# A change to a kernel

A Trainium2 kernel in raw Bass. Each change is traced through the code before it is run; then its result is given, and at the end why.

## The inputs

From the reference program:

~~~python
D_MODEL = 1024
BATCH = 1
SEQ = 1024
DEPTH = 2
DEC_BATCH = 8
DEC_SEQ = 4
PAST_LEN = 2048
PAGE_SIZE = 128
N_MIXERS = 2
N_MLA_LAYERS = (DEPTH + 1) // 2
N_RWKV_LAYERS = DEPTH // 2
N_META = 16
D_FF = 4 * D_MODEL
RMS_EPS = 1e-6
NEG_INF = -1e30
MLA_HEADS = 8
QK_NOPE = 128
QK_ROPE = 64
V_HEAD = 128
Q_LORA = 3 * D_MODEL // 8
KV_LORA = D_MODEL // 4
ROPE_THETA = 10000.0
ATTN_SCALE = (QK_NOPE + QK_ROPE) ** -0.5
Q_BLOCK = 128
RWKV_HEAD = 64
RWKV_HEADS = D_MODEL // RWKV_HEAD
DECAY_LORA = 64
AAA_LORA = 64
GATE_LORA = 128
GN_EPS = 64e-5
kernel_name = 'mla_rwkv7_hybrid_step'
~~~

The reference program's inputs, by name, type and shape:

~~~text
x_prompt: float32 [1, 1024, 1024]
x_sample: float32 [8, 4, 1024]
cache_kv_latent: float32 [1, 160, 128, 256]
cache_k_rope: float32 [1, 160, 128, 64]
state_wkv: float32 [1, 8, 16, 64, 64]
state_shift: float32 [1, 8, 1024]
page_table: int32 [8, 16]
meta_tokens: float32 [16, 1024]
norm_mix: float32 [2, 1024]
norm_ffn: float32 [2, 1024]
norm_final: float32 [1024]
mla_w_qkv_a: float32 [1, 1024, 704]
mla_q_a_norm: float32 [1, 384]
mla_kv_a_norm: float32 [1, 256]
mla_w_q_b: float32 [1, 384, 1536]
mla_w_kv_b: float32 [1, 256, 2048]
mla_w_o: float32 [1, 1024, 1024]
rwkv_mu: float32 [1, 6, 1024]
rwkv_w_r: float32 [1, 1024, 1024]
rwkv_w_k: float32 [1, 1024, 1024]
rwkv_w_v: float32 [1, 1024, 1024]
rwkv_w_o: float32 [1, 1024, 1024]
rwkv_decay_w0: float32 [1, 1024]
rwkv_decay_w1: float32 [1, 1024, 64]
rwkv_decay_w2: float32 [1, 64, 1024]
rwkv_a_w0: float32 [1, 1024]
rwkv_a_w1: float32 [1, 1024, 64]
rwkv_a_w2: float32 [1, 64, 1024]
rwkv_g_w1: float32 [1, 1024, 128]
rwkv_g_w2: float32 [1, 128, 1024]
rwkv_k_k: float32 [1, 1024]
rwkv_k_a: float32 [1, 1024]
rwkv_r_k: float32 [1, 16, 64]
rwkv_ln_w: float32 [1, 1024]
rwkv_ln_b: float32 [1, 1024]
ffn_w_up: float32 [2, 1024, 4096]
ffn_w_down: float32 [2, 4096, 1024]
~~~

## The kernel

This version passes the check below. Parts that the changes do not touch are left out, as marked.

~~~python
from contextlib import ExitStack
import concourse.bass as bass
from concourse import mybir
F32 = mybir.dt.float32
F32R = mybir.dt.float32r
I32 = mybir.dt.int32
ALU = mybir.AluOpType
ACT = mybir.ActivationFunctionType
AX = mybir.AxisListType.X
P = 128
D = 1024
KT = D // P
# ... lines 13 to 19 left out
TAIL = T - 8 * P
# ... lines 21 to 111 left out
    def add(self, ins, by=1):
# ... lines 113 to 119 left out
        self.eng, self.banks, self.filled, self.drained = eng, banks, Tally(filled), drained
    def bank(self, free=False, ahead=0):
        n = self.filled.n + ahead
        if n >= len(self.banks) and not free:
            self.eng.wait_ge(self.drained, self.filled.value(len(self.banks) - 1 - ahead))
        return self.banks[n % len(self.banks)]
    def done(self, ins):
        self.filled.add(ins)
# ... lines 128 to 132 left out
    def wait(self, eng, chunk, n=None):
# ... lines 134 to 139 left out
        self.eng, self.banks, self.filled, self.drained = eng, banks, filled, Tally(drained)
    def bank(self):
        self.eng.wait_ge(self.filled, self.drained.value(-1))
        return self.banks[self.drained.n % len(self.banks)]
# ... lines 144 to 146 left out
    def do(self, ins, tally=None):
        self.last = self.order if tally is None else tally
        self.last.add(ins)
    def settle(self):
        self.eng.wait_ge(self.last.sem, self.last.value())
def program(nc, A, O):
    ctx = ExitStack()
    with ctx:
# ... lines 155 to 158 left out
        bank = ctx.enter_context(nc.psum_tensor("bank", [P, 8, 512], F32))
# ... lines 160 to 164 left out
        hT = sb("hT", [P, KT, T])
# ... lines 166 to 180 left out
        def tiles_of(layer, at):
            fb = exact(f"fb{layer}", at["fb"], 2, KT, TH)
            lo = {"11": fb[:, 0, 0:4, :], "21": fb[:, 0, 4:8, :], "T3": fb[:, 1, 0:4, :], "22": fb[:, 1, 4:8, :]}
            for name in ("T1", "T2", "T4"):
                lo[name] = exact(f"lo{name}_{layer}", at[name], 4, TH)
            hi = {name: exact(f"hi{name}_{layer}", first, 4, TH) for name, first in at["hi"].items()}
            wlo = {name: exact(f"wlo{name}_{layer}", at["w"][2 * n + 1], 4, P) for n, (name, _) in enumerate(SEVEN)}
            whi = {name: exact(f"whi{name}_{layer}", at["w"][2 * n], 4, P) for n, (name, _) in enumerate(SEVEN)}
            w2lo = {name: exact(f"wlo{name}_2{layer}", at["w_2"][2 * n + 1], 4, P) for n, (name, _) in enumerate(SEVEN)}
            w2hi = {name: exact(f"whi{name}_2{layer}", at["w_2"][2 * n], 4, P) for n, (name, _) in enumerate(SEVEN)}
            t_lo, t_hi = [[{name: exact(f"{part}{s}{name}_{layer}", at[part][s][n], 2, TS) for n, (_, name) in enumerate(SEVEN)}
                           for s in range(2)] for part in ("t_lo", "t_hi")]
            dn_hi, dn_lo = [[exact(f"{part}{layer}_{k}", first, D) for k, first in enumerate(at[part])] for part in ("dn_hi", "dn_lo")]
            u_hi, u_lo = [[exact(f"{part}{layer}_{p}", first, 4, PIECES[p][1]) for p, first in enumerate(at[part])] for part in ("u_hi", "u_lo")]
# ... lines 195 to 243 left out
        token_rows = [c_in(D) for _ in range(8)]
# ... lines 245 to 260 left out
        scale_diag = [of_tokens(w) for _, w in PIECES]
# ... lines 262 to 290 left out
        cT = [n4(3, 512) for _ in range(2)]
# ... lines 292 to 297 left out
        past = [m3(NPG, KVL + ROPE) for _ in range(3)]
# ... lines 299 to 305 left out
        class Feed:
            def __init__(self, at, tiles):
# ... lines 308 to 315 left out
                self.wlo32 = [{name: tile(at[w][2 * n + 1], 4, P) for n, (name, _) in enumerate(SEVEN)} for w in ("w", "w_2")]
                self.raw = tile(at["raw"], KT, FG)
                self.halves = [tile(at[raw], 4, 2, 2 * P) for raw in ("raw", "raw_2")]
                self.t32 = [{name: tile(at["t_lo"][s][n], 2, TS) for n, (_, name) in enumerate(SEVEN)} for s in range(2)]
# ... lines 320 to 325 left out
                self.first_sums = {"S3": t1[:, :, TS:TS + P], "S1": t1[:, :, TS + P:TS + 2 * P]} if at is FEED_AT[0] else {}
# ... lines 327 to 329 left out
                self.raw_u = [tile(first, 4, w) for first, (_, w) in zip(at["u_lo"], PIECES)]
# ... lines 331 to 337 left out
        def raw_block(f, name, half=None):
# ... lines 339 to 353 left out
        w_raw = [g(KT, 256) for _ in range(2)]
        g(2 * KT * 256)
        w_mu = g(KT, P)
        stage = [g(NT * 256) for _ in range(2)]
# ... lines 358 to 363 left out
        AR = [zx(8, 2, P)]
        Bt, Kt, rate = [zx(8, P) for _ in range(3)]
# ... lines 366 to 370 left out
        rc, kc, sw, pinc, pinv, cum, kk, kx = [q(8, P) for _ in range(8)]
# ... lines 372 to 380 left out
        lnw, lnb = q(D), q(D)
# ... lines 382 to 387 left out
        Sm, S = q(8, P), q(8, P)
# ... lines 389 to 393 left out
        Btok = q(D)
# ... lines 395 to 399 left out
        Ktok = q(D)
# ... lines 401 to 408 left out
        MA = [ma_0, hx[:, 2048:4096]]
# ... lines 410 to 456 left out
        mark = {}
        in_s, rows_s, zero_s = sem("tables_loaded"), sem("rows_loaded"), sem("zeroed")
# ... lines 459 to 468 left out
        page_s = [[sem(f"pages_loaded{i}_{n}") for n in range(4)] for i in range(3)]
# ... lines 470 to 508 left out
        coef_b, y_b, zt_b = Beat(sem("bonus_factors")), Beat(sem("outputs_ready")), Beat(sem("z_turned"))
# ... lines 510 to 516 left out
        ka_b, e32_b, x4_b, x5_b, xt_b, kf_b = [Beat(sem("key_factor_rest"))] + [Beat(sem(n), k) for n, k in (("blocks_of_32", 2), ("spread_16", 2), ("spread_32", 2), ("spread_turned", 2), ("key_factors", 1))]
# ... lines 518 to 544 left out
        def _(pe):
# ... lines 546 to 555 left out
            def turn(out, src, rows):
                return pe.transpose(out, src, ident[0:rows, 0:rows])
# ... lines 558 to 571 left out
            def sums_at(layer, q, ks, b):
                if q < 3 or ks == (0, 4):
                    folded(f"squares{layer}_{q}")
# ... lines 575 to 610 left out
            def turn_tiles(tiles):
                for t in tiles:
                    w = P if t < 8 else TAIL
                    pe.wait_ge(tile_s[t], 32 if t == 0 else 16 if t < 3 else 48 if t < 6 else 64)
                    for half, ring in enumerate((ra, rv)):
                        b = ring.bank()
                        for k in range(4):
                            ins = turn(b[:, k * w:(k + 1) * w], token_rows[t][0:w, (4 * half + k) * P:(4 * half + k + 1) * P], w)
# ... lines 619 to 669 left out
            for k in range(KT):
                ins = turn(b[:, k * NROW:(k + 1) * NROW], rows_in[0:NROW, k * P:(k + 1) * P], NROW)
# ... lines 672 to 704 left out
            def latent_tiles(tiles):
                for t in tiles:
                    w = QT if t < NQ else ND
                    b = ra.bank()
                    for k in range(2):
                        turn(b[0:w, k * P:(k + 1) * P], ckv[:, k, t * QT:t * QT + w], P)
                    ra.done(turn(b[0:w, KVL:KVL + ROPE], kfull[0:ROPE, t * QT:t * QT + w], ROPE))
# ... lines 712 to 744 left out
            def project(hh, p, when):
# ... lines 746 to 748 left out
                mark["projected"][when, hh, p] = rv.filled.n
            def two_heads(last):
                when = "last" if last else "loop"
                for hh in range(2):
                    b = ra.bank()
                    for k in range(2):
                        ins = turn(b[:, k * P:(k + 1) * P], wkv[:, k, hh * 256:hh * 256 + NOPE], P)
# ... lines 756 to 785 left out
                    def turn_probs(n_):
# ... lines 787 to 789 left out
                        for j in range(0, q + 1, 4):
                            n = min(4, q + 1 - j)
                            b = ra.bank()
                            for t in range(n):
                                ins = turn(b[0:QT, t * QT:(t + 1) * QT], probs[n_ % 3][0:QT, (j + t) * QT:(j + t + 1) * QT], QT)
# ... lines 795 to 805 left out
                    for n in range(NQ + 3):
                        if n < NQ:
                            scores(Q_ORDER[n])
                        elif hh == 0:
                            project(1, n - NQ, when)
                        elif not last:
                            if n == NQ:
                                raw_queries()
                            elif n == NQ + 1:
                                rotated(1)
                                project(0, 0, when)
                            else:
                                project(0, 1, when)
                                project(0, 2, when)
# ... lines 820 to 852 left out
            def turn_pages(n, piece):
# ... lines 854 to 856 left out
                for k, d in enumerate(depth):
                    b = ra.bank()
                    for g in range(4):
                        ins = turn(b[0:d, g * P:(g + 1) * P], past[par][:, 4 * piece + g, k * P:k * P + d], P)
# ... lines 861 to 880 left out
            def turn_probs(n):
                pe.wait_ge(exp_s, prob_t.n + n + 1)
                b = ra.bank()
                for piece in range(4):
                    ins = turn(b[:, piece * P:(piece + 1) * P], sd[n % 2][:, piece * P:(piece + 1) * P], P)
                ra.done(ins)
                b = ra.bank()
                ra.done(turn(b[0:ND, 0:ND], sd[n % 2][0:ND, 512:512 + ND], ND))
# ... lines 889 to 1096 left out
            for half in range(2):
                b = ra.bank()
                for k in range(4):
                    ins = turn(b[0:9, k * P:(k + 1) * P], nT[:, 4 * half + k, NP - 1:T:DS], P)
# ... lines 1101 to 1118 left out
            def key_sums(c, w):
                sq_b.wait(pe, c)
                rv.done(sums_by_head(rv.bank(), w))
# ... lines 1122 to 1140 left out
            def before_half(c, ar, d):
                b_b.wait(pe, c)
                on_halves(Bt, range(4 * d, 4 * d + 4), lambda rows, ct: ar[rows, ct, 0, :], P)
# ... lines 1144 to 1186 left out
            def first_chunk(blk, p):
# ... lines 1188 to 1191 left out
                if (blk, p) == (2, 0):
                    key_sums(0, P)
# ... lines 1194 to 1197 left out
            big(2, True, first_chunk)
            meet(pe, here)
            mark["chunks_a"], mark["chunks_v"] = ra.filled.n, rv.filled.n
            def turn_b_k(c, w):
                bk_b.wait(pe, c)
                for src in (Bt, Kt):
                    for half in range(2):
                        b = ra.bank()
# ... lines 1206 to 1211 stand in the diff
            def turn_bonus(w, summed_at):
                apart(a_drained, ra.filled.value(ra.filled.n - summed_at))
                b = ra.bank(free=ra.filled.n - summed_at <= 3)
                ra.done(turn(b[0:w, 0:P], bonus_rows[:, 0:w], P))
            def keep_busy(ring):
                b = ring.bank()
                mm(b[:, 0:2 * P], ident, table[:, 0:2 * P], True, True)
            def gates(c, w):
# ... lines 1220 to 1223 left out
            def turn_z(c, w, out):
                z_b.wait(pe, c)
                for half in range(2):
                    b = ra.bank()
                    for k in range(4):
                        ct = 4 * half + k
                        ins = turn(b[:, k * w:(k + 1) * w], out[0:w, ct * P:(ct + 1) * P], w)
# ... lines 1231 to 1242 left out
            def before_half_tail(ar, d):
                b_b.wait(pe, 8)
                tail_halves(Bt, range(4 * d, 4 * d + 4), lambda rows, ct: ar[rows, ct, 0:1, 0:TAIL], 1)
            def b_with_r(d, ar):
                on_halves(Bt, range(4 * d, 4 * d + 4), lambda rows, ct: ar[rows, ct, 1, :], P)
            def k_with_both(d, n, ar):
                on_halves(Kt, range(4 * d + 2 * n, 4 * d + 2 * n + 2),
                          lambda rows, ct: ar[rows, ct, :, :].rearrange("p a w -> p (a w)"), 2 * P)
            def narrow(ring, drained):
                apart(ring.drained, ring.filled.value(min(ring.filled.n - drained, 3)))
# ... lines 1253 to 1270 stand in the diff
                        ins = mm(b[rows, j * 32:(j + 1) * 32], W4[rows, j * 64:(j + 1) * 64], XD[rows, h * 32:(h + 1) * 32], True, True)
                rv.done(ins)
            def level_32(c, d, ma, filler):
                apart(x5_b.sem, c * x5_b.per + d + 1)
                b = narrow(ra, ra.filled.n - 3)
                for j in range(8):
                    for rows, cols in diagonal(8 * d + j):
                        ins = mm(b[rows, j * 64:(j + 1) * 64], ma[rows, cols], X5[rows, j * 64:(j + 1) * 64], True, True)
                ra.done(ins)
                w5_at = ra.filled.n
                filler()
                xt_b.wait(pe, c, d + 1)
                keep_busy(ra)
                b = narrow(ra, w5_at)
                for j in range(8):
                    for rows, cols in diagonal(j):
                        ins = mm(b[rows, j * 64:(j + 1) * 64], W5[rows, j * 64:(j + 1) * 64], XT[rows, cols], True, True)
                ra.done(ins)
            def level_64(d, ma, fillers):
                crossed_at = ra.filled.n
                fillers[2]()
                keep_busy(ra)
                b = narrow(ra, crossed_at)
                for j in range(8):
                    ins = turn(b[0:64, j * 64:(j + 1) * 64], XT[0:64, j * P:j * P + 64], 64)
                ra.done(ins)
                turned_at = ra.filled.n
                fillers[0]()
                keep_busy(ra)
                b = narrow(ra, turned_at)
                for j in range(8):
                    h = 8 * d + j
                    ins = mm(b[64:P, j * 64:(j + 1) * 64], ma[0:64, h * P + 64:(h + 1) * P], XW6[0:64, j * 64:(j + 1) * 64], True, True)
                ra.done(ins)
                w6_at = ra.filled.n
                fillers[1]()
                b = narrow(ra, w6_at)
                for j in range(8):
                    ins = mm(b[0:64, j * 64:(j + 1) * 64], XW6[64:P, j * 64:(j + 1) * 64], XT[64:P, j * P + 64:(j + 1) * P], True, True)
                ra.done(ins)
            def chunk(c, par, nth, finish=True, prepare=True, wn=P):
                ar, v, ma = AR[par], vt[par], MA[par]
                def first_sums(d):
                    s_b.wait(pe, c)
                    b = ra.bank()
                    for k in range(4):
                        mm(b[:, k * P:(k + 1) * P], ar[:, 4 * d + k, 0, :], Sm[:, 4 * d + k, :], k == 0, False, True)
                    for j in range(8):
                        h = 8 * d + j
                        ins = mm(b[:, j * RN:(j + 1) * RN], NR[:, j * 2 * P:j * 2 * P + P],
                                 v[:, h * RN:(h + 1) * RN], False, j == 7, True)
                    ra.done(ins)
                def finals(d, taken, stated):
                    keep_busy(ra)
# ... lines 1325 to 1334 left out
                    for k in range(4):
                        ct = 4 * d + k
                        mm(b[:, k * P:(k + 1) * P], Btok[:, ct * P:(ct + 1) * P], SA[:, k * P:(k + 1) * P], True, False)
                        ins = mm(b[:, k * P:(k + 1) * P], Ktok[:, ct * P:(ct + 1) * P], v[:, ct * P:(ct + 1) * P], False, True)
# ... lines 1339 to 1345 left out
                        mm(b[:, j * RN:(j + 1) * RN], RR[:, j * P:(j + 1) * P], SA[:, j * RN:(j + 1) * RN], False, False, True)
                        ins = mm(b[:, j * RN:(j + 1) * RN], NR[:, j * 2 * P + P:j * 2 * P + 2 * P], v[:, h * RN:(h + 1) * RN],
                                 False, j == 7, True)
                    ra.done(ins)
                def nothing():
                    pass
                def when(flag, f):
# ... lines 1353 to 1374 stand in the diff
                    for _ in range(4):
                        keep_busy(ra)
                def before(d):
                    if wn == TAIL:
                        before_half_tail(AR[1 - par], d)
                    else:
                        before_half(c + 1, AR[1 - par], d)
                level_32(c, 1, ma, when(prepare, lambda: before(0)))
                level_64(1, ma, [nothing, lambda: first_sums(1), when(prepare, lambda: before(1))])
                finals(1, when(finish, lambda: turn_z(c - 1, P, Y[1 - par])), nothing)
            chunk(0, 0, 0, finish=False)
# ... lines 1386 to 1388 left out
            chunk(7, 1, 3, wn=TAIL)
# ... lines 1390 to 1395 left out
            tail_halves(Bt, range(8), lambda rows, ct: ar[rows, ct, 1:2, 0:w], 1)
            bk_b.wait(pe, c)
            for d in range(2):
                tail_halves(Kt, range(4 * d, 4 * d + 4), lambda rows, ct: ar[rows, ct, :, 0:w], 2)
            mark["tail_masked"] = rv.filled.n
            bonus_sums(c, w)
            bonus_at = ra.filled.n
            turn_b_k(c, w)
            mark["tail_tokens"] = ra.filled.n
            turn_bonus(w, bonus_at)
            def turn_state(state):
                b = ra.bank()
                for m in range(4):
                    ins = turn(b[:, m * P:(m + 1) * P], state[:, 2 * m:2 * m + 2, :], P)
# ... lines 1410 to 1463 left out
            def change(n):
                b = rv.bank()
                for ct in range(8):
                    for z, rows in enumerate(halves_of):
                        cols = slice((2 * ct + z) * RN, (2 * ct + z + 1) * RN)
                        out = b[rows, turned_at_ct(ct) * RN:(turned_at_ct(ct) + 1) * RN]
                        if n == 0:
                            mm(out, Btok[0:NMETA, cols], SA_tail[0:NMETA, cols], True, False)
                            ins = mm(out, Ktok[0:NMETA, cols], v[0:NMETA, cols], False, True)
# ... lines 1473 to 1510 left out
            def turn_out(t):
                w = P if t < 8 else TAIL
                for half, ring in enumerate((ra, rv)):
                    b = ring.bank()
                    for k in range(4):
                        ins = turn(b[0:w, k * P:(k + 1) * P], hT[:, 4 * half + k, t * P:t * P + w], P)
# ... lines 1517 to 1532 left out
        def _(sp):
# ... lines 1534 to 1783 left out
            load(lnb, A["rwkv_ln_b"][0].partition_broadcast(P), mixw_t)
# ... lines 1785 to 1825 left out
            by_sample(keys_4, 0, Btok)
            by_sample(keys_4, DS, Ktok)
# ... lines 1828 to 1837 left out
            for t in range(NT):
# ... lines 1839 to 1841 left out
                elif t < 8:
# ... lines 1843 to 1848 left out
        def _(pool):
# ... lines 1850 to 1858 left out
            pool.memset(token_sq, 1.0).then_inc(zero_s, 1)
            pool.memset(rows_in[0:NROW, :], 0.0).then_inc(zero_s, 1)
# ... lines 1861 to 1875 left out
            for _ in range(2):
                meet(pool, here)
            def feed(layer):
                f = space[layer]
                def sums(out, a, b, op):
                    return pool.tensor_tensor(out, a, b, op)
                def fourth(c, half, last_use):
# ... lines 1883 to 1885 left out
                    sums(shaped(lo32["S4"], half), raw_block(f, "A12", half), shaped(s2t, half), ALU.subtract).then_inc(sum_b[layer].sem, 1)
                    wh_b[layer].wait(pool, c, 7)
                    sum_b[layer].wait(pool, c, 4)
                    sums(lo["S4"][:, :, :], lo32["S4"], hi["S4"][:, :, :].bitcast(F32), ALU.subtract).then_inc(wl_b[layer].sem, 1)
                def prepared(c, half, last_use):
                    hi, lo, lo32 = weight_tiles(f, half)
                    def split(name, src, rounded, view=lambda t: t):
                        wh_b[layer].wait(pool, c, rounded)
                        sums(view(lo[name][:, :, :]), src, view(hi[name][:, :, :]).bitcast(F32), ALU.subtract).then_inc(wl_b[layer].sem, 1)
# ... lines 1895 to 1898 left out
                    sums(shaped(lo32["S3"], half), raw_block(f, "A11", half), raw_block(f, "A21", half), ALU.subtract).then_inc(sum_b[layer].sem, 1)
# ... lines 1900 to 1902 left out
                    sums(shaped(lo32["S1"], half), raw_block(f, "A21", half), raw_block(f, "A22", half), ALU.add).then_inc(sum_b[layer].sem, 1)
                    sum_b[layer].wait(pool, c, 2)
                    sums(shaped(s2t, half), shaped(lo32["S1"], half), raw_block(f, "A11", half), ALU.subtract).then_inc(sum_b[layer].sem, 1)
# ... lines 1906 to 1917 left out
                def fold_quarter(q, ks=(0, KT)):
                    fold(f"squares{layer}_{q}", f.sq_of[q][ks], ks[1])
                def first_sums():
                    raw_loaded(pool, 0, 0, None, "A11")
                    sums(f.first_sums["S3"], raw_block(f, "A11"), raw_block(f, "A21"), ALU.subtract).then_inc(sum_b[0].sem, 1)
                    raw_loaded(pool, 0, 0, None, "A22")
                    sums(f.first_sums["S1"], raw_block(f, "A21"), raw_block(f, "A22"), ALU.add).then_inc(sum_b[0].sem, 1)
                    sum_b[0].wait(pool, 0, 2)
                    sums(s2t, f.first_sums["S1"], raw_block(f, "A11"), ALU.subtract).then_inc(sum_b[0].sem, 1)
                def first_splits():
                    hi, lo, _ = weight_tiles(f, None)
                    order = ["A11", "S3", "S2", "S1", "A12", "A22"]
                    for name in ("A11", "S2", "S3", "S1", "A12", "A22"):
                        src = s2t if name == "S2" else f.first_sums[name] if name in f.first_sums else raw_block(f, name)
                        wh_b[0].wait(pool, 0, order.index(name) + 1)
                        sums(lo[name][:, :, :], src, hi[name][:, :, :].bitcast(F32), ALU.subtract).then_inc(wl_b[0].sem, 1)
# ... lines 1934 to 1938 left out
                else:
                    first_sums()
# ... lines 1941 to 1995 left out
            def bonus(c, w):
                bk_b.wait(pool, c)
                lane.do(pool.tensor_tensor(kx[:, :, 0:w], kx[:, :, 0:w], rc[:, :, 0:w], ALU.mult))
                lane.settle()
                lane.do(pool.tensor_tensor(kx[:, :, 0:w], kx[:, :, 0:w], wide(R_RK, w), ALU.mult), bonus_b.tally)
            def bonus_terms(c, par, w, out):
                coef_b.wait(pool, c)
# ... lines 2003 to 2016 stand in the diff
                zt_b.wait(pool, c)
                pool.dma_start(z_d[:, :, bass.ds(c * P, P)], zbuf).then_inc(z_out.sem, 16)
            def chunk(c, par, finish=True, prepare=True, wn=P):
                if finish:
                    low_b.wait(pool, c)
                    bonus(c, P)
                if prepare:
                    scale_keys(c + 1, wn)
                if finish:
                    y_b.wait(pool, c - 1)
                    bonus_terms(c - 1, 1 - par, P, vt[1 - par])
                if finish:
                    group_norm(c - 1, P, Y[1 - par], vt[1 - par])
                if wn == TAIL:
                    sums_before(c + 1, wn)
                    pool.memset(XT_tail, 0.0).then_inc(zero_s, 1)
                if prepare:
                    decay_r(c + 1, 1 - par, wn)
                if wn == TAIL:
                    bonus(c + 1, wn)
                if finish:
                    store_z(c - 1)
            split_weights(0)
            for n in range(12):
# ... lines 2041 to 2046 left out
                if n == 11:
                    bonus(0, P)
# ... lines 2049 to 2055 left out
            ins.then_inc(zero_s, 1)
            chunk(0, 0, finish=False)
# ... lines 2058 to 2060 left out
            chunk(7, 1, wn=TAIL)
# ... lines 2062 to 2081 left out
        def _(act):
# ... lines 2083 to 2086 left out
            def take(dst, rows, cols, view=None):
                b = ring.bank()[0:rows, 0:cols]
                lane.do(act.copy(dst, b if view is None else view(b)), ring.drained)
# ... lines 2090 to 2101 left out
            def take_tiles(tiles):
                for t in tiles:
                    w = P if t < 8 else TAIL
                    take(hT[:, 0:4, t * P:t * P + w], P, 4 * w, lambda b: b.rearrange("p (k w) -> p k w", k=4))
# ... lines 2106 to 2129 left out
            def scales_out(p):
                at, w = PIECES[p]
                take(std[:, at:at + w], P, w)
# ... lines 2133 to 2143 left out
            act.wait_ge(zero_s, 2)
# ... lines 2145 to 2190 left out
            for t in range(4):
                take(ctok[0:QT, t, :], QT, KVL + ROPE)
            latent_deviations(3, 2)
            for t in range(4, NQ + 1):
                w = QT if t < NQ else ND
                take(ctok[0:w, t, :] if t < NQ else ctok_new[0:w, :], w, KVL + ROPE)
            meet(act, here)
            exp_t, qpe_t = Tally(exp_s), Tally(turned_s)
            def round_projected(hh, p, when, i=0):
                at, w = PIECES[p]
                for n, dst in ((mark["projected"][when, hh, p] - 1, q_hi), (mark["projected"][when, hh, p], k_hi)):
# ... lines 2202 to 2209 left out
            def two_heads(i, last):
                when, at = ("last", 0) if last else ("loop", i)
                for hh in range(2):
                    take(wukT, P, 2 * P)
# ... lines 2214 to 2219 left out
                    def turn(n_):
                        q = Q_ORDER[n_]
                        for j in range(0, q + 1, 4):
                            n = min(4, q + 1 - j)
                            take(pT[n_ // 2 % 2][0:QT, j:j + n, q % 2, :], QT, n * QT, lambda b: b.rearrange("p (j w) -> p j w", j=n))
                    for n, q in enumerate(Q_ORDER):
                        if n in ROWS_AT:
                            first = 4 * ROWS_AT.index(n)
                            rows = min(4, NQ - first)
                            take(vtok[0:QT, first * VH:(first + rows) * VH], QT, rows * VH)
                        if n == 3:
                            take_sample_queries()
                        if n >= 2:
                            turn(n - 2)
# ... lines 2234 to 2237 left out
                    if hh == 0:
                        round_projected(1, 0, when, at)
                    turn(NQ - 2)
                    if hh == 0:
                        round_projected(1, 1, when, at)
                    elif not last:
                        round_rotated()
                        round_projected(0, 0, when, at)
                    turn(NQ - 1)
                    if hh == 0:
                        round_projected(1, 2, when, at)
                    elif not last:
                        round_projected(0, 1, when, at)
                        round_projected(0, 2, when, at)
                    act.wait_ge(out_s, out_n)
                    low = min(Q_ORDER[NQ - 2:])
                    take(oT[:, bass.ds(i * 2 + hh, 1), low * QT:(low + 2) * QT], P, 2 * QT, lambda b: b.rearrange("p (a w) -> p a w", a=1))
# ... lines 2255 to 2267 left out
            def pages_out(piece):
                for k, d in enumerate((P, P, ROPE)):
                    take(cT[piece % 2][0:d, k, :], d, 512)
# ... lines 2271 to 2277 left out
            def probs_out():
                take(pTd[:, :, :], P, 512, lambda b: b.rearrange("p (n r) -> p n r", n=4))
                take(pTn[0:ND, :], ND, ND)
            def outputs_out(n):
                take(olT[:, :, :, n, :], P, 2 * ND, lambda b: b.rearrange("p (k h q) -> p k h q", k=2, h=H))
# ... lines 2283 to 2298 left out
            def feed(layer):
# ... lines 2300 to 2318 left out
                def round_weights(c, name, last_use, half=None):
                    hi, lo, lo32 = weight_tiles(f, half)
                    i = [n for n, _ in SEVEN].index(name)
# ... lines 2322 to 2326 left out
                    else:
                        sum_b[layer].wait(act, c, summed)
                        src = s2t if name == "S2" else lo32[name]
                        if layer == 0 and isinstance(c, int) and c == 0 and name in f.first_sums:
                            src = f.first_sums[name]
# ... lines 2332 to 2531 left out
            for half in range(2):
                take(shift_out[:, half * 512:(half + 1) * 512], 9, 512)
# ... lines 2534 to 2567 left out
            def diagonals(c, ma):
                m_b.wait(act, c)
                for i in range(4):
                    rows = slice(32 * i, 32 * i + 32)
                    act.activation(DD[rows, :].rearrange("p (h w) -> p h w", h=RH),
                                   ma[rows, :].rearrange("p (h w) -> p h w", h=RH)[:, :, 32 * i:32 * i + 32], ACT.Copy, scale=-1.0)
# ... lines 2574 to 2578 left out
                signal(act.drain(), diag_b)
            def spread_tail():
                low_b.wait(act, 8)
                act.wait_ge(zero_s, 4)
                act.copy(heads(XT_tail, TAIL, RH)[0:32, :, 0:32], heads(XD, 32, RH)[0:32])
                act.copy(heads(XT_tail, TAIL, RH)[32:TAIL, :, 32:TAIL], heads(XD, 32, RH)[32:TAIL, :, 0:16])
                act.drain().then_inc(xt_tail_s, 1)
            def tokens(w):
# ... lines 2587 to 2592 stand in the diff
                take(coef[par][0:w, 0:RH].rearrange("p (j g z) -> p g j z", j=2, g=4), w, P,
                     lambda b: b.rearrange("p (g n) -> p g n", g=4)[:, :, 0:4].rearrange("p g (j z) -> p g j z", j=2))
                signal(act.drain(), coef_b)
            def quadrants(dst, w, src):
                for i in range(4):
                    rows = slice(32 * i, 32 * i + 32)
                    at = 32 * i % w
                    ins = act.copy(heads(dst, w)[rows, :, at:at + 32], heads(src, 32)[rows, :, :])
# ... lines 2601 to 2608 left out
            def spread_16(c, d):
                low_b.wait(act, c)
                if not isinstance(c, int) or c > 0 or d > 0:
                    e32_b.wait(act, c, d)
                signal(pair_blocks(X4, XE[:, d * 256:(d + 1) * 256]), x4_b)
            def spread_32(c, d):
                e32_b.wait(act, c, d + 1)
                signal(pair_blocks(X5[:, 0:512], XE32), x5_b)
                signal(quadrants(XT, P, XD32), xt_b)
            def take_w_32():
                b = ring.bank()
                for rows in (32, 96):
                    ins = act.activation(heads(W5[:, 0:512], 64)[rows:rows + 32, :, 0:32], heads(b[:, :], 64)[rows:rows + 32, :, 0:32], ACT.Copy, scale=-1.0)
                lane.do(ins, ring.drained)
            def take_x_32():
                b = ring.bank()
                for rows in (0, 64):
                    ins = act.copy(heads(XT, P)[rows:rows + 32, :, rows + 32:rows + 64], heads(b[:, :], 64)[rows:rows + 32, :, 32:64])
                lane.do(ins, ring.drained)
            def take_turned():
                take(XW6[0:64, :], 64, 512)
            def take_w_64():
                b = ring.bank()
                lane.do(act.activation(XW6[64:P, :], b[64:P, :], ACT.Copy, scale=-1.0), ring.drained)
# ... lines 2633 to 2651 left out
                var_b.wait(act, c)
                signal(act.activation(var[0:w, :], var[0:w, :], ACT.Sqrt, bias=eps[0:w, 1:2], scale=1.0 / RN), ystd_b)
            def take_z(dst, w):
                for half in range(2):
                    take(dst[:, 4 * half:4 * half + 4, :], P, 4 * w, lambda b: b.rearrange("p (k w) -> p k w", k=4))
            def z_to_store(c):
                if not isinstance(c, int) or c > 0:
                    z_out.wait(act, c - 1)
# ... lines 2660 to 2684 stand in the diff
                    both_rates(c + 1, wn)
                spread_16(c, 1)
                if prepare:
                    decays(c + 1, wn, wn == TAIL)
                take(Y[par][:, 0:512], P, 512)
                if wn == TAIL:
                    decays_before(c + 1, wn)
                if prepare:
                    key_factors(c + 1, wn)
                spread_32(c, 1)
                take_w_32()
                take_x_32()
                take_turned()
                if wn == TAIL:
                    diagonals_tail()
                elif prepare:
                    diagonals(c + 1, MA[1 - par])
                take_w_64()
                take(P1, P, 512)
                take_x_64()
# ... lines 2705 to 2716 stand in the diff
                    lora_columns(0, P)
                    both_rates(0, P)
                if (n, p) == (9, 1):
                    square_keys(0, P)
                if (n, p) == (9, 2):
                    decays(0, P)
                if (n, p) == (10, 0):
                    norms(0, P)
# ... lines 2725 to 2728 left out
            for n in range(12):
# ... lines 2730 to 2735 left out
                for p, (at, w) in enumerate(PIECES):
                    if m == 2:
                        for tiles in [(3 * p, 3 * p + 1), (3 * p + 2,)] if p < 2 else [(6, 7), (8,)]:
                            rows = P if tiles[0] < 8 else TAIL
                            take(stage[par][0:rows, tiles[0] * 256:(tiles[-1] + 1) * 256], rows, 256 * len(tiles))
                    else:
                        for m_ in range(2):
                            take(stage[par][:, m_ * T + at:m_ * T + at + w], P, w)
# ... lines 2744 to 2751 left out
                    round_mixed(2, 2)
                if n == 3:
                    for p, (at, w) in enumerate(PIECES):
                        b = ring.bank()
                        lane.do(act.activation(gate[:, at:at + w], b[:, 0:w], ACT.Sigmoid), ring.drained)
                        if p > 0:
                            round_mixed(1, p - 1)
# ... lines 2759 to 2764 stand in the diff
            chunk(0, 0, finish=False)
            for c in range(1, 7):
                chunk(c, c % 2)
            chunk(7, 1, wn=TAIL)
            gate_columns(7, P)
            bonus_out(TAIL)
            tokens(TAIL)
            bonus_factors(0, TAIL)
            squares(7, P, Y[1])
            for n in STATE_ORDER:
                take(states[n], P, 512, lambda b: b.rearrange("p (k n) -> p k n", n=RN))
# ... lines 2776 to 2778 left out
            for half in range(2):
                take(FT[:, 4 * half:4 * half + 4], P, 8 * TAIL, lambda b: b.rearrange("p (k a t) -> p k a t", k=4, a=2))
            take_z(zT[:, :, 7 * P:8 * P], P)
            signal(act.drain(), zt_b)
            for dst in (P1_tail, SA_tail, Y[0]):
                for half in range(2):
                    (negated if dst is SA_tail else take)(dst[0:TAIL, half * 512:(half + 1) * 512], TAIL, 512)
            signal(act.drain(), y_b)
            def new_out(n):
                take(state_0 if n == 0 else states[n - 1], P, 512, lambda b: b.rearrange("p (k n) -> p k n", n=RN))
# ... lines 2789 to 2813 left out
        def _(dve):
# ... lines 2815 to 2818 left out
            def take(dst, rows, cols, view=None):
                b = ring.bank()[0:rows, 0:cols]
                lane.do(dve.tensor_copy(dst, b if view is None else view(b)), ring.drained)
# ... lines 2822 to 2841 left out
            def take_tiles(tiles):
                for t in tiles:
                    w = P if t < 8 else TAIL
                    take(hT[:, 4:8, t * P:t * P + w], P, 4 * w, lambda b: b.rearrange("p (k w) -> p k w", k=4))
            take_tiles(range(0, 3))
            take(prm[:, :, :], P, KT * NROW, lambda b: b.rearrange("p (k r) -> p k r", k=KT))
# ... lines 2848 to 2927 left out
            def take_raw_queries():
                for at, w in PIECES:
                    take(qraw[:, at:at + w], P, w)
# ... lines 2931 to 2948 left out
            def two_heads(i, last):
                for hh in range(2):
# ... lines 2951 to 2977 left out
                    for n in range(NQ + 3):
# ... lines 2979 to 2984 left out
                        elif n >= NQ and not last:
                            if n == NQ:
                                take_raw_queries()
                            elif n == NQ + 1:
# ... lines 2989 to 2995 left out
                        if 4 <= n < NQ + 2 and n % 2 == 0:
# ... lines 2997 to 2999 left out
                            take(oT[:, bass.ds(i * 2 + hh, 1), low * QT:(low + 2) * QT], P, 2 * QT,
# ... lines 3001 to 3024 left out
            def scores_out(n):
                st = dstat[:, n % 2]
                take(sd[n % 2][:, 0:512], P, 512)
# ... lines 3028 to 3065 left out
            for h in range(H):
                take(oT[:, h, NP:T], P, ND)
# ... lines 3068 to 3384 left out
            def sums(c, w, last=False):
                t = slice(0, w)
                sw_b.wait(dve, c)
                if last:
                    for k in range(8):
                        ins = dve.tensor_tensor_scan(cum[:, k, t], mix("tail_restart"), sw[:, k, t], 0.0, ALU.mult, ALU.add)
                    signal(ins, cum_b)
                    lane.settle()
                else:
                    lane.do(dve.tensor_tensor_scan(flat(cum, P), mix("restart"), flat(sw, P), 0.0, ALU.mult, ALU.add))
                    lane.settle()
                    lane.do(dve.tensor_copy(mid[:, 0:8].unsqueeze(2), cum[:, :, 63:64]))
                    lane.settle()
                    signal(dve.tensor_tensor(cum[:, :, t], cum[:, :, t], mid[:, 0:8].unsqueeze(2).broadcast_to([P, 8, w]),
                                             ALU.subtract), cum_b)
# ... lines 3400 to 3418 left out
            def b_keys(c, w):
# ... lines 3420 to 3425 left out
                signal(dve.tensor_tensor(Bt[:, :, t], kk[:, :, t], pinv[:, :, t], ALU.mult), b_b)
            def k_keys(c, w):
# ... lines 3428 to 3431 left out
                signal(dve.tensor_tensor(Kt[:, :, t], kx[:, :, t], pinv[:, :, t], ALU.mult), bk_b)
# ... lines 3433 to 3442 left out
            def before_keys(c, ma):
                for d in range(2):
                    masked(ma[:, d * 1024:(d + 1) * 1024], 4, mix("below"), P)
# ... lines 3446 to 3461 left out
            def level_16(d):
                b = ring.bank()
                lane.do(dve.tensor_tensor(heads(W4[:, 0:512], 64), heads(b[:, :], 64),
                                          mix("siblings_16").unsqueeze(1).broadcast_to([P, 8, 64]), ALU.mult), ring.drained)
            def blocks_32(c, d):
                b = ring.bank()
                lane.do(dve.tensor_tensor(XD32, XD[:, d * 256:(d + 1) * 256], b[:, 0:256], ALU.add), ring.drained)
                lane.settle()
                signal(dve.transpose(heads(XE32, 32), heads(XD32, 32)), e32_b)
# ... lines 3471 to 3561 left out
                                          halves.unsqueeze(1).broadcast_to([P, 4, P]), ALU.mult), ring.drained)
            def new_summed(d):
                cts = slice(4 * d, 4 * d + 4)
                new = P1.rearrange("p (k w) -> p k w", k=4)
                lane.settle()
                tt(new, new, Sm[:, cts, :], ALU.add)
                lane.settle()
# ... lines 3569 to 3586 stand in the diff
                    clamp(c + 1, wn)
                if finish:
                    variances(c - 1, P)
                if prepare:
                    inverse_norms(c + 1, wn)
                if finish:
                    scale_outputs(c - 1, P, Y[1 - par])
                new_taken()
                new_summed(0)
# ... lines 3596 to 3608 stand in the diff
                    gated(c - 1, P, Y[1 - par])
                if wn == TAIL:
                    before_keys_tail()
                elif prepare:
                    before_keys(c + 1, MA[1 - par])
                if prepare:
                    k_keys(c + 1, wn)
                if prepare:
                    low_inverses(c + 1)
                new_taken()
                if wn == TAIL:
# ... lines 3620 to 3628 left out
            sums(0, P)
# ... lines 3630 to 3645 left out
            chunk(0, 0, finish=False)
            for c in range(1, 7):
                chunk(c, c % 2)
            chunk(7, 1, wn=TAIL)
# ... lines 3650 to 3657 left out
            for at, n in GATES:
                take(gates_tail[:, at:at + n], TAIL, n)
# ... lines 3660 to 3762 left out
    half = ROPE // 2
# ... lines 3764 to 3767 left out
def kernel(**inputs):
# ... lines 3769 to 3772 left out
    arrays, ins, outs = {}, {}, {}
# ... lines 3774 to 3778 left out
        ins[name] = nc.dram_tensor("in_" + name, a.shape, mybir.dt.from_np(a.dtype), kind="ExternalInput").ap()
# ... lines 3780 to 3783 left out
    return tuple(r.results[0]["out_" + name] for name, _ in _OUTS)
~~~

## The check

Each version is built for the chip and then run in the instruction-level simulator with its race detector on. The run must end, and the outputs must be finite and agree with the reference within bounds. A version can fail by a data race, a semaphore race, a deadlock, NaN or inf, wrong values, a read of memory that it has not written, or a refusal by the build. The simulator fills memory that was never written with NaN and refuses most reads of bytes that still belong to an earlier tile.

## Change 1, to the kernel above

~~~diff
--- before.py
+++ after.py
@@ -1206,6 +1206,12 @@
                         for k in range(4):
                             ins = turn(b[0:w, k * P:(k + 1) * P], src[:, 4 * half + k, 0:w], P)
                         ra.done(ins)
+            def turn_keys(src):
+                for half in range(2):
+                    b = ra.bank()
+                    for k in range(4):
+                        ins = turn(b[0:P, k * P:(k + 1) * P], src[:, 4 * half + k, 0:P], P)
+                    ra.done(ins)
             def bonus_sums(c, w):
                 bonus_b.wait(pe, c)
                 ra.done(sums_by_head(ra.bank(), w))
@@ -1253,18 +1259,16 @@
                 return ring.bank(free=True)
             def diagonal(h):
                 return [(slice(z * 64, (z + 1) * 64), slice(h * P + z * 64, h * P + (z + 1) * 64)) for z in range(2)]
-            def level_16(c, d, ma, filler):
+            def crossed_16(c, d, ma):
                 apart(x4_b.sem, c * x4_b.per + d + 1)
                 b = narrow(rv, rv.filled.n - 3)
                 for j in range(8):
                     for rows, cols in diagonal(8 * d + j):
                         ins = mm(b[rows, j * 64:(j + 1) * 64], ma[rows, cols], X4[rows, j * 64:(j + 1) * 64], True, True)
                 rv.done(ins)
-                w4_at = rv.filled.n
-                filler()
-                if d == 1:
-                    keep_busy(rv)
-                b = narrow(rv, w4_at)
+                return rv.filled.n
+            def joined_16(d, crossed_at):
+                b = narrow(rv, crossed_at)
                 for j in range(8):
                     h = 8 * d + j
                     for rows, _ in diagonal(h):
@@ -1353,22 +1357,30 @@
                     return f if flag else nothing
                 r_b.wait(pe, c)
                 b_with_r(0, ar)
+                crossed_at = crossed_16(c, 0, ma)
                 bk_b.wait(pe, c)
                 k_with_both(0, 0, ar)
+                joined_16(0, crossed_at)
                 k_with_both(0, 1, ar)
-                level_16(c, 0, ma, lambda: turn_b_k(c, P))
-                bonus_sums(c, P)
-                bonus_at = ra.filled.n
-                for _ in range(2):
-                    keep_busy(ra)
-                level_32(c, 0, ma, lambda: turn_bonus(P, bonus_at))
+                keep_busy(ra)
+                level_32(c, 0, ma, lambda: turn_keys(Bt))
                 v_in[par].wait(pe, nth)
-                level_64(0, ma, [when(prepare, lambda: key_sums(c + 1, wn)), lambda: first_sums(0), nothing])
+                def bonus():
+                    bonus_sums(c, P)
+                    mark["bonus_at"] = ra.filled.n
+                def sums():
+                    if prepare:
+                        key_sums(c + 1, wn)
+                    first_sums(0)
+                    turn_bonus(P, mark["bonus_at"])
+                level_64(0, ma, [bonus, sums, lambda: turn_keys(Kt)])
                 finals(0, when(prepare, lambda: rates(c + 1, wn, 0)), when(prepare, lambda: (rates(c + 1, wn, 1), key_scales(c + 1, wn))))
+                crossed_at = crossed_16(c, 1, ma)
                 b_with_r(1, ar)
+                joined_16(1, crossed_at)
                 k_with_both(1, 0, ar)
                 k_with_both(1, 1, ar)
-                level_16(c, 1, ma, nothing)
+                keep_busy(ra)
                 if finish:
                     gates(c - 1, P)
                 else:
@@ -2003,14 +2015,14 @@
                 lane.do(pool.tensor_tensor(out[0:w, :].rearrange("p (h n) -> p h n", n=RN),
                                            vt[par][0:w].rearrange("p (h n) -> p h n", n=RN),
                                            coef[par][0:w, 0:RH].unsqueeze(2).broadcast_to([w, RH, RN]), ALU.mult))
+                lane.settle()
+                lane.do(pool.tensor_tensor(out[0:w, :], out[0:w, :], lnb[0:w, :], ALU.add))
             def sums_before(c, w):
                 cum_b.wait(pool, c)
                 lane.do(pool.tensor_tensor(sw[:, :, 0:w], cum[:, :, 0:w], sw[:, :, 0:w], ALU.subtract), cumx_b.tally)
             def group_norm(c, w, out, terms):
                 scaled_b.wait(pool, c)
                 lane.do(pool.tensor_tensor(out[0:w, :], out[0:w, :], lnw[0:w, :], ALU.mult))
-                lane.settle()
-                lane.do(pool.tensor_tensor(out[0:w, :], out[0:w, :], lnb[0:w, :], ALU.add))
                 lane.settle()
                 lane.do(pool.tensor_tensor(out[0:w, :], out[0:w, :], terms[0:w, :], ALU.add), gn_b.tally)
             def store_z(c):
@@ -2587,6 +2599,9 @@
                 for dst in (Btok, Ktok):
                     for half in range(2):
                         take(dst[0:w, half * 512:(half + 1) * 512], w, 512)
+            def keys_out(dst):
+                for half in range(2):
+                    take(dst[:, half * 512:(half + 1) * 512], P, 512)
             def bonus_out(w):
                 take(bonus_rows[:, 0:w], P, w)
             def bonus_factors(par, w):
@@ -2660,25 +2675,26 @@
                 take_z(zbuf, P)
                 signal(act.drain(), zt_b)
             def chunk(c, par, finish=True, prepare=True, wn=P):
+                spread_32(c, 0)
+                take_w_32()
                 if prepare:
                     lora_columns(c + 1, wn)
-                tokens(P)
+                keys_out(Btok)
+                take_x_32()
+                keys_out(Ktok)
+                take_turned()
                 bonus_out(P)
-                spread_32(c, 0)
-                take_w_32()
-                bonus_factors(par, P)
                 if prepare:
                     square_keys(c + 1, wn)
-                take_x_32()
+                take_w_64()
                 if finish:
                     squares(c - 1, P, Y[1 - par])
-                take_turned()
-                take_w_64()
                 if prepare:
                     norms(c + 1, wn)
                 if finish:
                     deviations(c - 1, P)
                 take(P1, P, 512)
+                bonus_factors(par, P)
                 take_x_64()
                 negated(SA, P, 512)
                 if prepare:
@@ -2705,12 +2721,12 @@
                 negated(SA, P, 512)
                 if finish:
                     z_to_store(c - 1)
+                if wn != TAIL and prepare:
+                    spread_16(c + 1, 0)
                 take(Y[par][:, 512:1024], P, 512)
                 signal(act.drain(), y_b)
                 if wn == TAIL:
                     spread_tail()
-                elif prepare:
-                    spread_16(c + 1, 0)
             def first_chunk(n, p):
                 if (n, p) == (8, 2):
                     act.wait_ge(xm_s, mixed_before("v") + 3)
@@ -2759,6 +2775,7 @@
                     round_mixed(1, 2)
             meet(act, here)
             act.wait_ge(blank_s, 1)
+            act.wait_ge(zero_s, 3)
             spread_16(0, 0)
             for par in range(2):
                 act.wait_ge(stg_s[par], staged_n)
@@ -3569,18 +3586,17 @@
                 tt(S[:, cts, :], new, dend[:, 4 * d:4 * d + 4].unsqueeze(2).broadcast_to([P, 4, P]), ALU.mult)
             def chunk(c, par, finish=True, prepare=True, wn=P):
                 b_with_r()
+                level_16(0)
                 k_with_both(0)
+                blocks_32(c, 0)
                 k_with_both(1)
                 if finish:
                     y_b.wait(dve, c - 1)
-                level_16(0)
-                if finish:
                     new_summed(1)
                     lane.settle()
                 if isinstance(c, int) and c == 0:
                     dve.wait_ge(zero_s, 3)
                 scale_state()
-                blocks_32(c, 0)
                 if finish:
                     centre(c - 1, P, Y[1 - par])
                 if prepare:
@@ -3596,13 +3612,13 @@
                 if prepare:
                     normed_keys(c + 1, wn)
                     sums(c + 1, wn, wn == TAIL)
+                level_16(1)
                 b_with_r()
+                blocks_32(c, 1)
                 k_with_both(0)
                 k_with_both(1)
-                level_16(1)
                 if prepare:
                     a_keys(c + 1, 1 - par, wn)
-                blocks_32(c, 1)
                 if prepare:
                     b_keys(c + 1, wn)
                 if finish:
~~~

### Trace

**Step 1. The diff, hunk by hunk.**
- PE `turn_keys(src)`: two `ra` banks of four transposes, with no wait of its own.
- PE `level_16` becomes `crossed_16` and `joined_16` on `rv`. The filler and `keep_busy(rv)` go.
- PE `chunk`: new order on both rings, `mark["bonus_at"]`, and new fillers for `level_32` and `level_64`.
- Pool: the `lnb` add moves from `group_norm` to `bonus_terms`.
- ACT `keys_out(dst)`: two takes of 512 columns.
- ACT `chunk`: reordered. `spread_16(c + 1, 0)` moves before the last Y take and `y_b`.
- ACT prologue: `act.wait_ge(zero_s, 3)`.
- DVE `chunk`: `level_16` and `blocks_32` move for both d.

**Step 2. Do fills and drains of `ra` agree for d=0?**
`level_64` runs `fillers[2]`, turned, `fillers[0]`, crossed, `fillers[1]`, last product. PE fills w32, Bt×2, x32, Kt×2, turned, bonus sums, w64, first sums, turned bonus, x64. ACT drains `take_w_32`, `keys_out(Btok)`, `take_x_32`, `keys_out(Ktok)`, `take_turned`, `bonus_out`, `take_w_64`, `take(P1)`, `bonus_factors`, `take_x_64`. That is 12 against 12, kind by kind. `keep_busy` calls no `done`, so it shifts nothing.

**Step 3. And `rv`?**
For d=0 PE fills b_with_r, crossed, k(0,0), joined, k(0,1). DVE runs `b_with_r`, `level_16(0)`, `k_with_both(0)`, `blocks_32`, `k_with_both(1)`. For d=1 PE fills crossed, b_with_r, joined, k, k, and DVE runs `level_16(1)`, `b_with_r`, `blocks_32`, k, k. Key sums and key scales stay between the groups. The orders match.

**Step 4. Are the `narrow` waits strong enough?**
From `bank()`, `value(k)` stands for n − k. `joined_16(0, crossed_at)` follows one `k_with_both`. The body of `on_halves` is left out, but its output is 2×2×256 = 1024 columns, hence two banks. The difference is 2, within 3, so `rv.drained` must reach `crossed_at` and W4 is written. For d=1, b_with_r is 8×128 = 1024 columns, again 2.
In `level_64(0)` the differences are 2 (Kt turns), 1 (bonus sums) and 2 (first sums, turned bonus). In `level_32(0)` the difference is 2. Each reaches the needed take and leaves bank n % 4 drained if each ring has four banks, as the min with 3 implies.

**Step 5. Is `bonus_rows` ready when `turn_bonus` reads it?**
`mark["bonus_at"]` is set right after `bonus_sums`. The wait is for `a_drained` to reach that count, which includes `bonus_out`. Two fills have followed, so `free` is true by `<= 3`, and two outstanding banks leave the next one free. ACT issues `bonus_out` before `take_w_64`, so there is no cycle.

**Step 6. `turn_keys` lacks `bk_b.wait`.**
PE executed `bk_b.wait(pe, c)` before `k_with_both(0, 0, ar)`, which covers Bt and Kt. Overwriting comes with `b_keys(c + 1)` and `k_keys(c + 1)`. Both follow DVE's takes of k(1,·), filled by PE after both turns. Matmuls complete in program order, as the Trainium skill states under TensorE, so that fill proves the turns finished.

**Step 7. `crossed_16(c, 0)` now runs before `bk_b.wait`. Is `ma` written?**
It waits on `x4_b`, signalled by `spread_16(c, 0)` after `low_b.wait(act, c)`. DVE issues `low_inverses` after `before_keys`, so the mask results precede X4. The chain holds transitively.

**Step 8. `spread_16(c + 1, 0)` before `y_b`: hazard or cycle?**
X4's last reader is `crossed_16(c, 1)`. ACT has already taken the second SA, filled after it on PE, so no reader is left. The wait needs `low_b(c + 1)`. DVE issues `low_inverses(c + 1)` after `gated(c - 1)` and `before_keys(c + 1)` and before its next `y_b.wait`. The z turn is taken in `z_to_store`, still ahead of the spread. Pool's `group_norm(c - 1)` needs `y_b(c - 1)`, one chunk back. `e32_b` for both halves of c is already due. No printed edge needs `y_b(c)`. At c=7 the spread is skipped and `spread_tail` stays last.

**Step 9. `spread_32(c, 0)` at the head of ACT's chunk.**
It needs `blocks_32(c, 0)`, which now precedes `y_b.wait(dve, c - 1)`. X5 and XT were last read by products before the Y fill of c − 1, already taken. XD32 and XE32 are overwritten at c only after PE passed `xt_b` for c − 1 and filled `rv`.

**Step 10. First trip: DVE's `zero_s` wait now follows `blocks_32(0, 0)`.**
ACT used to inherit the zeroing through that wait and `e32_b`. The new `act.wait_ge(zero_s, 3)` precedes `spread_16(0, 0)`; PE's crossed product waits on `x4_b`, and DVE's `level_16(0)` on that fill. All of them stay behind the memsets. Pool's third increment comes before its `chunk(0, 0)`; the lines just before it are left out, but `bonus(0, P)` needs only `bk_b(0)` in print.

**Step 11. `key_sums` sits later, after w64's product. Cycle?**
PE needs `sq_b(c + 1)`. ACT issues `square_keys` before `take_w_64`. `norms` waits on DVE work fed by key sums and `deviations` on DVE work issued behind it, and both come before `take(P1)`. PE issues `key_sums` before `first_sums`, so this moves. `first_sums` needs `s_b`, from `scale_state`, after `y_b(c - 1)`.
P1 is shared: DVE's `new_summed(1)` reads it before `scale_state`, and ACT's take follows `s_b`, so the read is safe.

**Step 12. `bonus_sums` reads Pool's product later. Could kx be overwritten?**
Pool's `scale_keys(c + 1)` follows `bonus(c, P)`, and its waits are left out. `both_rates(c + 1)` comes after the d=0 solution, and `bonus_out` still precedes `square_keys`. No printed line overwrites kx early; this remains the least visible place.

**Step 13. Tokens and coefficients.**
Btok and Ktok are overwritten after ACT took the Y of c − 1, filled after their readers. PE's `finals(0)` reads them behind later counts of `a_drained`. `coef[par]` is written before `coef_b`; Pool reads it in the next chunk.

**Step 14. The `lnb` move.**
Old: (Y·lnw + lnb) + terms. New: Y·lnw + (terms + lnb), the same up to rounding. A `lane.settle()` stands before the in-place add, and `group_norm` settles after its multiply and before reading `terms`, which covers both. vt's readers finished before `y_b(c - 1)`. The `lnb` load wait is left out; the first use moves only within Pool's chunk 1. Tail calls are left out, but `group_norm` takes `terms` either way.

**Step 15. Weighing.**
Ring orders, counts and first-trip zeroing close, apart from what rests on left-out lines. The riskiest new access is X4's early overwrite by `spread_16(c + 1, 0)`, closed by the preceding `negated(SA, P, 512)`. What is left besides is the hidden waits of `scale_keys`. The forecast is that the version passes.

Verdict before the run: it passes the check (chance of passing: 80 in 100).

### Result

The version passed the check.

## Why change 1 passed

A near version failed with a data race:

~~~text
RaceCondition: Single-core race (core 0)
WRITE(hT) without proper synchronization with prior op WRITE(hT) which is Pool instruction #428, but this WRITE is only synchronized with Pool instructions through #424.
Prior Instruction I-16552 :  PL Memset out=[dt.float32@hT_set+1024:[[8576, 128], [1, 512]]] mode=Const constant=0 
Current Instruction I-18984 : ACT Activation wait:S[blocks_of_32]>=1 out=[dt.float32@hT_set+1024:[[8576, 128], [64, 8], [1, 32]]] in=[dt.float32@arena_set+29664:[[42166, 128], [1, 256]], 0, dt.float32@table_set+1004:[[1006, 128], [1, 1]], 0] func=ActivationFunctionType.Identity 
~~~

From that version to this one:

~~~diff
--- before.py
+++ after.py
@@ -2776,4 +2776,5 @@
             meet(act, here)
             act.wait_ge(blank_s, 1)
+            act.wait_ge(zero_s, 3)
             spread_16(0, 0)
             for par in range(2):
~~~

The easiest thing to lose was the zeroing in ACT's first trip. The old DVE order ran `dve.wait_ge(zero_s, 3)`, `scale_state()`, then `blocks_32(c, 0)`, so `e32_b` told ACT that the blocks were ready and also that Pool's memsets had completed. The change puts `blocks_32(c, 0)` ahead of that wait, and ACT opens its chunk with `spread_32(c, 0)`.

The near version shows the loss. ACT I-18984 waits only on `S[blocks_of_32]>=1` and writes 8 blocks of 32 columns at stride 64 in hT. Pool's memset I-16552 (#428) clears 512 columns from the same offset, and ACT is ordered only through Pool #424. The write is likely `pair_blocks(X5[:, 0:512], XE32)`: the message prints only the addresses, the semaphore and an Identity activation. A late memset could erase the copied blocks.

The only line that differs is `act.wait_ge(zero_s, 3)` before `spread_16(0, 0)`. Two increments are printed at the start of Pool's program; the third is `ins.then_inc(zero_s, 1)`, just before its `chunk(0, 0, finish=False)`. Every later ACT write is therefore behind that memset. The rule that two writes to the same bytes need an ordering comes from the message.

The trace in hindsight. The forecast was right. Step 10 decided it: it saw that ACT "used to inherit the zeroing through that wait and `e32_b`" and named the new wait that replaces it, though without naming X5 as the exposed tile. Step 15 ranked X4's early overwrite as the riskiest access; the near run puts the demonstrated risk at the zeroing instead. Left-out lines carried part of steps 4 (`on_halves`), 10 (the lines just before Pool's `chunk(0, 0)`), 11 (what feeds `norms` and `deviations`), 12 (`scale_keys` waits), 13 (the start of `finals`) and 14 (the `lnb` load wait and tail calls). The pass settles those doubts for the simulator; a chip run is not run.

To carry over. When a producer moves ahead of a wait on its own engine, list every consumer that relied on its signal to carry that wait, here the first-trip zeroing, and check that each consumer is still ordered behind what that wait proved, by its own wait or through another signal, before its first access to those bytes.
